# A change to a kernel

A Trainium2 kernel in raw Bass. Each change is traced through the code before it is run; then its result is given, and at the end why.

## The inputs

From the reference program:

~~~python
D_MODEL = 2048
BATCH = 1
SEQ = 256
DEPTH = 2
Q_BLOCK = 128
ROPE_THETA = 500000.0
ROPE_FRACTION_DENOM = 4
NORM_EPS = 1e-6
A_HEADS = 4
A_QK_DIM = 64
A_V_DIM = 128
B_HEADS = 4
B_HEAD_DIM = 128
IDX_HEADS = 8
IDX_DIM = 64
IDX_TOPK_MAX = 256
C_HEADS = 8
C_NOPE_DIM = 128
C_ROPE_DIM = 64
C_QK_DIM = C_NOPE_DIM + C_ROPE_DIM
C_V_DIM = 128
C_KV_RANK = 512
N_BRANCHES = 3
A_OUT = A_HEADS * A_V_DIM
B_OUT = B_HEADS * B_HEAD_DIM
C_OUT = C_HEADS * C_V_DIM
MIX_WIDTH = A_OUT + B_OUT + C_OUT
IN_WIDTHS = (
    A_HEADS * 2 * A_QK_DIM,
    A_HEADS * 2 * A_QK_DIM,
    A_OUT,
    B_HEADS * B_HEAD_DIM,
    B_HEAD_DIM,
    B_HEAD_DIM,
    IDX_HEADS * IDX_DIM,
    IDX_DIM,
    IDX_HEADS,
    C_HEADS * C_QK_DIM,
    C_KV_RANK,
    C_ROPE_DIM,
    N_BRANCHES * D_MODEL,
)
IN_WIDTH = sum(IN_WIDTHS)
D_FF = ((8 * D_MODEL + 3 * 256 - 1) // (3 * 256)) * 256
kernel_name = 'hybrid_gated_diff_dsa_mla_block'
_drawn_inputs = setup_inputs
def setup_inputs(seed: int = 0) -> dict:
    key = jax.random.key(seed)
    ks = jax.random.split(key, 20)
    def nrm(k, shape, scale):
        return jax.random.normal(k, shape, jnp.float32) * scale
    def gain(k, n):
        return 1.0 + 0.02 * jax.random.normal(k, (DEPTH, n), jnp.float32)
    return {
        'x': nrm(ks[0], (BATCH, SEQ, D_MODEL), 1.0),
        'attn_norm': gain(ks[1], D_MODEL),
        'w_in': nrm(ks[2], (DEPTH, D_MODEL, IN_WIDTH), D_MODEL ** -0.5),
        'a_q_norm': gain(ks[3], A_QK_DIM),
        'a_k_norm': gain(ks[4], A_QK_DIM),
        'a_lambda': nrm(ks[5], (DEPTH, 4, A_QK_DIM), 0.1),
        'a_sub_norm': gain(ks[6], A_V_DIM),
        'b_q_norm': gain(ks[7], B_HEAD_DIM),
        'b_k_norm': gain(ks[8], B_HEAD_DIM),
        'idx_k_norm': gain(ks[9], IDX_DIM),
        'c_q_norm': gain(ks[10], C_QK_DIM),
        'c_kv_norm': gain(ks[11], C_KV_RANK),
        'w_kv_b': nrm(ks[12], (DEPTH, C_KV_RANK, C_HEADS * (C_NOPE_DIM + C_V_DIM)), C_KV_RANK ** -0.5),
        'c_k_norm': gain(ks[13], C_QK_DIM),
        'w_branch': nrm(ks[14], (DEPTH, MIX_WIDTH, D_MODEL), MIX_WIDTH ** -0.5),
        'w_out': nrm(ks[15], (DEPTH, D_MODEL, D_MODEL), D_MODEL ** -0.5),
        'ffn_norm': gain(ks[16], D_MODEL),
        'w_gate_up': nrm(ks[17], (DEPTH, D_MODEL, 2 * D_FF), D_MODEL ** -0.5),
        'w_down': nrm(ks[18], (DEPTH, D_FF, D_MODEL), D_FF ** -0.5),
    }
def setup_inputs(seed=0):
    import zlib
    import numpy as np
    out = dict(_drawn_inputs(seed))
    spreads = {}
    factors = {'attn_norm': 3.419,
     'a_q_norm': 8.0,
     'a_k_norm': 8.0,
     'a_sub_norm': 7.711,
     'b_q_norm': 8.0,
     'b_k_norm': 8.0,
     'idx_k_norm': 6.831,
     'c_q_norm': 8.0,
     'c_kv_norm': 8.0,
     'c_k_norm': 8.0,
     'ffn_norm': 2.701}
    for name, (base, spread) in spreads.items():
        noise = np.random.default_rng([zlib.crc32(name.encode()), seed]).standard_normal(out[name].shape)
        drawn = base * np.exp(spread * noise) if base else spread * noise
        out[name] = __import__('jax').numpy.asarray(drawn.astype(out[name].dtype))
    for name, factor in factors.items():
        out[name] = (out[name] * factor).astype(out[name].dtype)
    return out
~~~

## The kernel

This version passes the check below. Parts that the changes do not touch are left out, as marked.

~~~python
import math
from contextlib import ExitStack, contextmanager
import numpy as np
import concourse.bass as bass
from concourse import mybir
from concourse.alu_op_type import AluOpType as ALU
F32 = mybir.dt.float32
F32R = mybir.dt.float32r
ACT = mybir.ActivationFunctionType
AX = mybir.AxisListType.X
ds = bass.ds
P = 128
SEQ, D, DEPTH = 256, 2048, 2
NT = SEQ // P
KT = D // P
A_HEADS, A_QK, A_V = 4, 64, 128
B_HEADS, B_DIM = 4, 128
I_HEADS, I_DIM = 8, 64
C_HEADS, C_NOPE, C_ROPE, C_V, C_RANK = 8, 128, 64, 128, 512
# ... lines 20 to 23 left out
D_FF = ((8 * D + 3 * 256 - 1) // (3 * 256)) * 256
W_COLS = [2 * A_HEADS * A_QK, 2 * A_HEADS * A_QK, A_HEADS * A_V, B_HEADS * B_DIM, B_DIM, B_DIM,
          I_HEADS * I_DIM, I_DIM, I_HEADS, C_HEADS * C_QK, C_RANK, C_ROPE]
AQ, AK, AV, BQ, BK, BV, IQ, IK, IW, CQ, CKV, CKR, GATES = [sum(W_COLS[:n]) for n in range(len(W_COLS) + 1)]
N = 512
KU = 2
RING = 4
UB = 8
PC = GATES // 10
PROJ1, PROJ2 = 6, 4
NG = 3 * D // N
NC = D // N
NF = D_FF // N
B_A = PROJ1 + PROJ2
B_KV = B_A + A_HEADS
B_C = B_KV + 1
B_BR = B_C + C_HEADS
B_OUT = B_BR + NC
B_FF = B_OUT + NC
B_DN = B_FF + 2 * NF
BLOCKS = B_DN + NF
assert PC * 10 == GATES and PC <= N and C_HEADS + A_HEADS == NG and NF % 2 == 1
G_A, G_KV, G_C, ACT_GROUPS = B_A, B_A + A_HEADS, B_A + A_HEADS + NC, B_A + NG + NC
V_OUT, V_FF, V_DN, DVE_GROUPS = 3 * NC, 4 * NC, 4 * NC + 2 * NF, 5 * NC + 2 * NF
CREDIT = 3
ROOTS = 5
KEYS = 3 * P
SEG = [(0, P), (P, 3 * P)]
NEG = -3e38
TAKEN = float(np.float32(-3.4e38))
ROT = {"a": A_QK // 4, "b": B_DIM // 4, "c": C_ROPE}
ROPE_AT = {"a": 0, "b": 2 * ROT["a"], "c": 2 * (ROT["a"] + ROT["b"])}
ROPE_W = 2 * sum(ROT.values())
GAINS = [("a_q_norm", A_QK), ("a_q_norm", A_QK), ("a_k_norm", A_QK), ("a_k_norm", A_QK), ("a_sub_norm", A_V),
         ("b_q_norm", B_DIM), ("b_k_norm", B_DIM), ("idx_k_norm", I_DIM), ("c_q_norm", C_QK), ("c_k_norm", C_QK)]
GA, _, _, _, GSUB, GBQ, GBK, GIK, GCQ, GCK, G_W = [sum(w for _, w in GAINS[:n]) for n in range(len(GAINS) + 1)]
# ... lines 60 to 68 left out
class Steps:
    def __init__(self, eng, sem, mark):
        self.eng, self.sem, self.mark, self.base, self.n = eng, sem, mark, 0, 0
    def hold(self):
        self.eng.sem_inc(self.mark, 1)
    def __call__(self, ins, wait=True):
# ... lines 75 to 79 left out
    def turn(self, i, count, stride):
        base, n = self.base, self.n
        self.base, self.n = base + n + i * stride, 0
        yield
        assert 0 < self.n < stride, (self.n, stride)
        self.eng.sem_inc(self.sem, stride - self.n)
        self.base, self.n = base, n + count * stride
def hybrid_trunk(nc, x, attn_norm, w_in, a_q_norm, a_k_norm, a_lambda, a_sub_norm, b_q_norm, b_k_norm,
                 idx_k_norm, c_q_norm, c_kv_norm, w_kv_b, c_k_norm, w_branch, w_out, ffn_norm,
                 w_gate_up, w_down, rope_tab, out):
    gain_of = dict(a_q_norm=a_q_norm, a_k_norm=a_k_norm, a_sub_norm=a_sub_norm, b_q_norm=b_q_norm,
                   b_k_norm=b_k_norm, idx_k_norm=idx_k_norm, c_q_norm=c_q_norm, c_k_norm=c_k_norm)
    gate_store = nc.dram_tensor("gate_store", (DEPTH * NG, P, NT * N), F32, kind="Internal").ap()
    with ExitStack() as ctx:
# ... lines 94 to 97 left out
        acc = ctx.enter_context(nc.psum_tensor("acc", [P, 8, 512], F32))
        xs = sb("xs", [P, NT, D])
        opa = [sb("opa_hi", [P, KT, SEQ], F32R), sb("opa_lo", [P, KT, SEQ], F32R)]
        opb = [sb("opb_hi", [P, KT, SEQ], F32R), sb("opb_lo", [P, KT, SEQ], F32R)]
        raw = sb("w_raw", [P, RING, KU, N])
        w_hi = sb("w_hi", [P, RING, KU, N], F32R)
        w_lo = sb("w_lo", [P, RING, KU, N], F32R)
# ... lines 105 to 110 left out
        gains = sb("gains", [P, G_W])
# ... lines 112 to 115 left out
        stats = sb("stats", [P, 48])
# ... lines 117 to 119 left out
        root_sb = sb("root_sb", [P, 48])
# ... lines 121 to 129 left out
        proj = arena[:, 0:NT * GATES].rearrange("p (t n) -> p t n", t=NT)
# ... lines 131 to 135 left out
        hid_t = arena[:, 0:4 * NF * SEQ].rearrange("p (k s) -> p k s", k=4 * NF)
        lamb = small[:, 3840:4096].rearrange("p (f d) -> p f d", f=4)
# ... lines 138 to 155 left out
        raw_landed = [sem(f"raw_landed{s}") for s in range(RING)]
        hi_ready, unit_done = sem("hi_ready"), sem("unit_done")
        lo_ready = sem("lo_ready")
        act_emptied, dve_emptied = sem("act_emptied"), sem("dve_emptied")
        const_landed, gains_landed = sem("const_landed"), sem("gains_landed")
        stored = [sem(f"stored{j}") for j in range(NC)]
        x_ready = [sem(f"x_ready{j}") for j in range(NC)]
        rope_landed = sem("rope_landed")
        pool_const, gcol_t, gains_free = sem("pool_const"), sem("gcol_t"), sem("gains_free")
# ... lines 165 to 167 left out
        gnow_ready = sem("gnow_ready")
        x_t, x_hi, x_lo = sem("x_t"), sem("x_hi"), sem("x_lo")
# ... lines 170 to 175 left out
        head = {h: {n: sem(f"{h}_{n}") for n in ("staged", "qk_t", "qk_sb", "scored", "maxed", "exped", "p_ready",
# ... lines 177 to 180 left out
        sig_ready, h_t, h_sb, jit_hi, jit_lo = (sem("sig_ready"), sem("h_t"), sem("h_sb"), sem("jit_hi"), sem("jit_lo"))
        block = ctx.enter_context(nc.Block())
        def units(l, blk):
            return l * (BLOCKS * UB) + blk * UB
        def lo_count(n, m):
            return n + (m + 1 + RING)
        def bank(pair, t=None, n=N):
            return acc[:, 2 * pair:2 * pair + 2, 0:n] if t is None else acc[:, 2 * pair + t, 0:n]
        @block.sync
        def _(sp):
            def weights(w, k_units):
                return w.rearrange("l (u k p) n -> p (l u) k n", k=KU, p=P), k_units
            win, wkv, wbr, wout, wgu, wdn = (weights(w_in, UB), weights(w_kv_b, 2), weights(w_branch, UB),
                                             weights(w_out, UB), weights(w_gate_up, UB), weights(w_down, 2 * NF))
            def unit(n, m, w, l, u, col, width=N):
                slot = m % RING
# ... lines 197 to 236 stand in the diff
            for j in range(NC):
                sp.wait_ge(x_ready[j], 16 * (DEPTH + 1))
                sp.dma_start(out_rows[:, :, j * N:(j + 1) * N], xs[:, :, j * N:(j + 1) * N]).then_inc(stored[j], 16)
            for j in range(NC):
                sp.wait_ge(stored[j], 16)
        @block.gpsimd
        def _(pool):
            pool.memset(ident[:, :], 0.0).then_inc(pool_const, 1)
            pool.memset(causal[:, :], 0.0).then_inc(pool_const, 1)
            pool.memset(raw[:, :, :, PC:N], 0.0).then_inc(pool_const, 1)
            pool.sem_inc(lo_ready, RING)
            pool.wait_ge(pool_const, 3)
            pool.affine_select(out=ident[:, :], in_=ident[:, :], compare_op=ALU.not_equal, fill=1.0, base=0,
                               pattern=[[-1, P]], channel_multiplier=1).then_inc(pool_const, 1)
            for b in (0, 2):
                d = causal[:, b * P:(b + 1) * P]
                pool.affine_select(out=d, in_=d, compare_op=ALU.is_ge, fill=NEG, base=0,
                                   pattern=[[-1, P]], channel_multiplier=1).then_inc(pool_const, 1)
        @block.tensor
# ... lines 256 to 268 stand in the diff
                    if need:
                        need(m)
                    unit(n, m0 + m, op, KU * m, pair, m == 0, m == UB - 1, width)
                    if m in after:
                        after[m]()
            def rows_to_cols(b0, rows, tiles=4):
                for k in range(tiles):
                    for t in range(NT):
                        at = k * SEQ + t * P
                        mm = pe.transpose(acc[:, b0 + at // 512, at % 512:at % 512 + P],
                                          rows[:, t, k * P:(k + 1) * P], ident[:, :])
                return mm
            def scores(out, q, k, done):
                for j in range(len(q)):
                    pe.matmul(out[:, 0:P], q[j][:, 0:P], k[j][:, 0:P], start=(j == 0), stop=(j == len(q) - 1))
                for j in range(len(q)):
                    mm = pe.matmul(out[:, P:KEYS], q[j][:, P:SEQ], k[j], start=(j == 0), stop=(j == len(q) - 1))
                if done is not None:
                    mm.then_inc(done, 1)
            def probs_t(b, e, done):
                for j in range(3):
                    mm = pe.transpose(acc[:, b, j * P:(j + 1) * P], e[:, j * P:(j + 1) * P], ident[:, :])
                mm.then_inc(done, 1)
            def out_t(b, v, pt, done):
                pe.matmul(acc[:, b, 0:SEQ], v[:, 0], pt[:, 0:SEQ], start=True, stop=False)
                pe.matmul(acc[:, b, P:SEQ], v[:, 1], pt[:, SEQ:KEYS], start=False, stop=True).then_inc(done, 1)
            pe.wait_ge(pool_const, 6)
# ... lines 296 to 316 stand in the diff
                    h = l * PROJ2 + i * 2
                    for e in range(2):
                        pe.wait_ge(act_emptied, g + (e + 1))
                        last = i * 2 + e == PROJ2 - 1
                        def ckv_cols():
                            pe.wait_ge(act_emptied, l * ACT_GROUPS + (2 + PROJ1 + 2))
                            pe.wait_ge(i_sb, h + e)
                            rows_to_cols(4, proj[:, :, CKV:CKV + C_RANK]).then_inc(ckv_t, 1)
                        def pair_t():
# ... lines 326 to 328 left out
                            for t in range(NT):
                                pe.transpose(acc[:, 4, t * P:(t + 1) * P], bq_rows[:, t], ident[:, :])
                                pe.transpose(acc[:, 4, SEQ + t * P:SEQ + (t + 1) * P], ik_rows[:, t], ident[:, :])
                                mm = pe.transpose(acc[:, 5, t * P:(t + 1) * P], proj[:, t, BK:BK + P], ident[:, :])
                            mm.then_inc(i_t, 1)
# ... lines 334 to 341 left out
                with pe.Fori(0, A_HEADS // 2) as i:
# ... lines 343 to 345 left out
                    for e in range(2):
                        pe.wait_ge(act_emptied, g + (e + 1))
                        def a_t():
                            pe.wait_ge(A["staged"], h + (e + 1))
                            for m in range(2):
                                for t in range(NT):
                                    mm = pe.transpose(acc[:, 4, m * SEQ + t * P:m * SEQ + (t + 1) * P],
                                                      qk_rows[:, m, t], ident[:, :])
                            mm.then_inc(A["qk_t"], 1)
# ... lines 355 to 373 left out
                for j in range(NC):
                    pe.wait_ge(act_emptied, l * ACT_GROUPS + (G_KV + j + 1))
                    if j == NC - 1:
                        pe.wait_ge(A["o_out"], (l + 1) * A_HEADS + 1)
# ... lines 378 to 380 left out
                with pe.Fori(0, C_HEADS // 2) as i:
# ... lines 382 to 385 left out
                    for e in range(2):
                        pe.wait_ge(act_emptied, g + (e + 1))
                        def c_t():
# ... lines 389 to 392 left out
                            for b, rows in ((4, q_rows), (5, k_rows)):
                                for j in range(2):
                                    for t in range(NT):
                                        mm = pe.transpose(acc[0:half, b, j * SEQ + t * P:j * SEQ + (t + 1) * P],
# ... lines 397 to 410 left out
                        def b_t():
                            pe.wait_ge(B["staged"], hb + 1)
                            for t in range(NT):
                                mm = pe.transpose(acc[:, 5, t * P:(t + 1) * P], bq_rows[:, t], ident[:, :])
# ... lines 415 to 428 left out
                def branches(n, j, after):
                    for r, (pair, k0, us) in enumerate(((0, 4, (0, 1)), (3, 8, (2, 3, 4, 5)), (1, 0, (6, 7)))):
                        pe.wait_ge(dve_emptied, l * DVE_GROUPS + j * 3 + (r + 1))
                        if after is first_chunk:
                            if r == 0:
                                pe.wait_ge(act_emptied, l * ACT_GROUPS + (ACT_GROUPS - 1 + 2))
                                pe.wait_ge(B["o_out"], (l + 1) * B_HEADS + 1)
                            if r == 2:
                                pe.wait_ge(act_emptied, (l + 1) * ACT_GROUPS + 2)
                                pe.wait_ge(ao_lo, l + 1)
                            if r == 1:
                                pe.wait_ge(C["o_out"], (l + 1) * C_HEADS + 1)
# ... lines 441 to 444 left out
                def ao_cols():
                    pe.wait_ge(ao_rows, l + 1)
                    rows_to_cols(4, proj[:, :, 0:A_HEADS * A_V]).then_inc(ao_t, 1)
                first_chunk = {2: ao_cols}
                branches(units(l, B_BR), 0, first_chunk)
                with pe.Fori(1, NC) as j:
                    n = pe.snap(units(l, B_BR) + j * UB)
                    def merged_rolled():
                        pe.wait_ge(m_rows, l * NC + j)
                        pe.wait_ge(m_lo, l * NC + j)
                        rows_to_cols(4, nat).then_inc(m_t, 1)
                    branches(n, j, {1: merged_rolled})
                def x_cols(j):
                    pe.wait_ge(dve_emptied, l * DVE_GROUPS + (CREDIT + V_OUT + j + 1))
                    pe.wait_ge(x_lo, l * (2 * NC) + (NC + j))
                    rows_to_cols(4, xs[:, :, j * N:(j + 1) * N]).then_inc(x_t, 1)
                for j in range(NC):
                    pe.wait_ge(dve_emptied, l * DVE_GROUPS + (CREDIT + (V_OUT - 3 + j if j < 2 else V_OUT + j - 2) + 1))
                    def last_merged():
                        pe.wait_ge(m_rows, l * NC + NC)
                        pe.wait_ge(m_lo, l * NC + NC)
                        rows_to_cols(4, nat).then_inc(m_t, 1)
# ... lines 467 to 471 left out
                    def next_x():
# ... lines 473 to 476 left out
                def hidden_t(j):
                    pe.wait_ge(dve_emptied, l * DVE_GROUPS + (j * 2 + (CREDIT + V_FF + 2)))
                    pe.wait_ge(h_sb, l * NF + j + 1)
                    rows_to_cols(4, nat).then_inc(h_t, 1)
# ... lines 481 to 485 left out
                for e in range(2):
                    pe.wait_ge(dve_emptied, l * DVE_GROUPS + (CREDIT + V_FF + e - 1))
                    whole(units(l, B_FF), e * UB, opb, e, {1: lambda: x_cols(NC - 1)} if e == 0 else {}, N,
                          need_ff if e == 0 else None)
                with pe.Fori(1, NF) as j:
                    n = pe.snap(units(l, B_FF) + j * (2 * UB))
                    for e in range(2):
                        pe.wait_ge(dve_emptied, l * DVE_GROUPS + j * 2 + (CREDIT + V_FF + e - 1))
                        if e == 0:
                            whole(n, 0, opb, 0, {1: lambda: hidden_t(j - 1)})
                        else:
                            whole(n, UB, opb, 1, {})
                def down(n, m0, kk, value, first, last, after={}):
                    pe.wait_ge(jit_lo, value)
                    for c in range(NC):
                        if first and c < 2:
                            pe.wait_ge(dve_emptied, l * DVE_GROUPS + (CREDIT + V_DN + c - 1))
                        if first and c == 2:
                            pe.wait_ge(h_sb, l * NF + (NF + 1))
                        for u in range(2):
                            unit(n, m0 + 2 * c + u, opa, 4 * (kk % 2) + KU * u, c, first and u == 0, last and u == 1)
                            if 2 * c + u in after:
                                after[2 * c + u]()
                down(units(l, B_DN), 0, 0, l * NF + 1, True, False, {1: lambda: hidden_t(NF - 1)})
                with pe.Fori(0, (NF - 3) // 2) as i:
# ... lines 511 to 518 stand in the diff
                return act.activation(out, in_, ACT.Copy, scale=scale)
            def hi(n, nq, m):
                s = m % RING
                act.wait_ge(raw_landed[s], nq + 16 * (m // RING + 1))
                act.wait_ge(unit_done, n + (m + 1))
                copy(w_hi[:, s], raw[:, s]).then_inc(hi_ready, 1)
            def through(n, nq, m0, after, units_=UB):
                for m in range(UB):
                    if m < units_:
                        hi(n, nq, m0 + m + RING)
                    if m in after:
                        after[m](n)
# ... lines 531 to 535 left out
            def done(n, m):
                act.wait_ge(unit_done, n + (RING + m + 1))
            def root(value, v, r):
                act.wait_ge(var_ready, value)
                act.activation(r, v, ACT.Sqrt).then_inc(root_ready, 1)
            def split_hi(value, t_sem, dst, b0, gain, h_sem):
                act.wait_ge(t_sem, value)
                src = acc[:, b0:b0 + 2, :].rearrange("p b (k s) -> p (b k) s", s=SEQ)
                if gain is None:
                    copy(dst, src).then_inc(h_sem, 1)
                    return
# ... lines 547 to 592 stand in the diff
                        through(n, nq, e * UB, {7: lambda n: leave_proj(n, e * UB + 7, e, i * (2 * PC) + e * PC)})
                root(l * ROOTS + 2, stats[:, 0:44], root_sb[:, 0:44])
                for i in range(PROJ2 // 2):
                    n, nq = bases(l, PROJ1 + i * 2)
                    h = l * PROJ2 + i * 2
                    for e in range(2):
                        def pair_sb(n):
                            act.wait_ge(i_t, h + (e + 1))
                            copy(q_t, acc[:, 4, :])
                            copy(bk_t[:, :], acc[:, 5, 0:SEQ]).then_inc(i_sb, 1)
# ... lines 603 to 614 left out
                def save_gate(n, m, e, value, chunk, saved):
# ... lines 616 to 619 left out
                    ins.then_inc(act_emptied, 1)
                    act.wait_ge(act_emptied, value)
# ... lines 622 to 631 left out
                with act.Fori(0, A_HEADS // 2) as i:
                    n, nq = bases(l, B_A, i, 2)
                    h = act.snap(l * A_HEADS + i * 2)
                    for e in range(2):
                        def a_qk_sb(n):
                            act.wait_ge(A["qk_t"], h + (e + 1))
                            copy(q_t, acc[:, 4, :]).then_inc(A["qk_sb"], 1)
                        def a_p_sb(n):
                            act.wait_ge(A["p_t"], h + (e + 1))
                            copy(p_t[:, 0], acc[:, 4, 0:KEYS]).then_inc(A["p_sb"], 1)
# ... lines 642 to 654 left out
                def leave_kv(m):
                    j = m // 2
                    done(n, m)
                    copy(kv_rows[:, :, j * N:(j + 1) * N], bank(j % 2)).then_inc(act_emptied, 1)
# ... lines 659 to 728 left out
                def load_c(n):
                    act.wait_ge(C["o_out"], (l + 1) * C_HEADS + 1)
# ... lines 731 to 765 left out
                def sigmoids(n, m, value):
                    done(n, m)
                    act.wait_ge(dve_emptied, value)
# ... lines 769 to 778 left out
                def first_sig(n):
                    act.wait_ge(rx_ready, l * 2 + 2)
                    sigmoids(n, UB - 1, l * DVE_GROUPS + (CREDIT + V_FF))
                through(n, nq, 0, {1: lambda n: x_hi_of(NC - 1), 4: first_ffn, 7: first_sig})
                through(n, nq, UB, {})
                with act.Fori(1, NF - 1) as j:
                    n, nq = bases(l, B_FF, j, 2)
                    through(n, nq, 0, {1: lambda n: hidden_sb(l * NF + j, j - 1),
                                       7: lambda n: sigmoids(n, UB - 1, l * DVE_GROUPS + j * 2 + (CREDIT + V_FF))})
                    through(n, nq, UB, {})
                def jit(value, kk, slot):
                    act.wait_ge(h_sb, value)
                    copy(opa[0][:, 4 * slot:4 * slot + 4], hid_t[:, ds(kk * 4, 4)]).then_inc(jit_hi, 1)
                n, nq = bases(l, B_FF + 2 * (NF - 1))
                through(n, nq, 0, {1: lambda n: hidden_sb(l * NF + NF - 1, NF - 2), 4: lambda n: jit(l * NF + 2, 0, 0),
                                   7: lambda n: sigmoids(n, UB - 1, l * DVE_GROUPS + (2 * (NF - 1) + CREDIT + V_FF))})
                n, nq = bases(l, B_DN - 1)
                through(n, nq, 0, {4: lambda n: jit(l * NF + 3, 1, 1)})
                n, nq = bases(l, B_DN)
                through(n, nq, 0, {1: lambda n: hidden_sb(l * NF + NF, NF - 1)})
                with act.Fori(0, (NF - 3) // 2) as i:
                    n, nq = bases(l, B_DN + 1, i, 2)
                    for e in range(2):
                        through(n, nq, e * UB, {1: lambda n: jit(l * NF + i * 2 + (e + 4), i * 2 + (e + 2), e)})
# ... lines 803 to 807 left out
        def _(dve):
            step = Steps(dve, dve_step, dve_mark)
            def wait(s, v):
                dve.wait_ge(s, v)
            def tt(out, a, b, op):
                return dve.tensor_tensor(out, a, b, op)
# ... lines 814 to 837 left out
            def reciprocal_roots(value, a, b, out, ready):
# ... lines 839 to 844 left out
                tt(out, y, z, ALU.mult).then_inc(ready, 1)
            def chunk_squares(j):
                v = tmp[:, 0:NT * N].rearrange("p (t n) -> p t n", t=NT)
                c = xs[:, :, j * N:(j + 1) * N]
                step(tt(v, c, c, ALU.mult))
                step(dve.tensor_reduce(xsq[:, :, j], v, AX, ALU.add))
            def row_factors(l, which, value):
                step(dve.tensor_reduce(stats[:, 0:NT], xsq[:, :, :], AX, ALU.add))
                mean(0, NT, D).then_inc(var_ready, 1)
                wait(var_ready, value)
                reciprocal_roots(value, 0, NT, rx[:, 2 * which:2 * which + 2], rx_ready)
                wait(rx_ready, l * 2 + which + 1)
            def split_lo(value, h_sem, hi_, lo_, b0, gain_, l_sem):
                wait(h_sem, value)
                src = acc[:, b0:b0 + 2, :].rearrange("p b (k s) -> p (b k) s", s=SEQ)
                if gain_ is None:
                    tt(lo_, src, hi_.bitcast(F32), ALU.subtract).then_inc(l_sem, 1)
# ... lines 862 to 866 left out
            def softmax_in(S, value, b0, maps, scale, mask):
                m0, m1 = maps[0], maps[-1] + 1
# ... lines 869 to 885 left out
            def lo(n, m):
                s = m % RING
                wait(hi_ready, n + (m + 1))
                tt(w_lo[:, s], raw[:, s], w_hi[:, s].bitcast(F32), ALU.subtract).then_inc(lo_ready, 1)
            def through(n, m0, after, units_=UB, before={}):
                for m in range(UB):
                    for f in before.get(m, ()):
                        f()
                    if m < units_:
                        lo(n, m0 + m + RING)
                    for f in after.get(m, ()):
                        f()
# ... lines 898 to 901 left out
            dve.sem_inc(dve_emptied, CREDIT)
            dve.sem_inc(gains_free, 1)
            dve.sem_inc(i_summed, 1)
            dve.sem_inc(head["a"]["o_out"], 1)
            dve.sem_inc(head["b"]["o_out"], 1)
            dve.sem_inc(head["c"]["o_out"], 1)
            dve.sem_inc(gate_saved, 16)
            wait(gcol_t, 1)
# ... lines 910 to 925 stand in the diff
                    dots = tmp[:, 0:2 * A_QK].rearrange("p (f d) -> p f d", f=2)
                    step(tt(dots, lamb[:, 0::2], lamb[:, 1::2], ALU.mult))
                    dve.tensor_reduce(lam[:, 0:2], dots, AX, ALU.add).then_inc(lam_dots, 1)
                    step(dve.tensor_scalar(gains[:, GSUB:GSUB + A_V], gains[:, GSUB:GSUB + A_V],
                                           laminit[:, ds(l, 1), 1:2].rearrange("p a b -> p (a b)"), None, ALU.mult))
                def projected(block):
                    wait(act_emptied, l * ACT_GROUPS + (2 + block + 1))
                s_a = stats[:, 0:32].rearrange("p (t h) -> p t h", t=NT)
# ... lines 934 to 943 stand in the diff
                    1: [lambda: projected_squares(BK, proj[:, :, BQ:BK], 4, stats[:, 34:42].rearrange("p (t h) -> p t h", t=NT)),
                        lambda: projected_squares(BV, proj[:, :, BK:BV], 1, stats[:, 42:44].rearrange("p (t h) -> p t h", t=NT))]})
                projected(PROJ1 - 1)
                squares(heads(proj[:, :, IK:IW], 1), stats[:, 32:34].rearrange("p (t h) -> p t h", t=NT))
                step(mean(0, 34, A_QK))
                mean(34, 44, B_DIM).then_inc(var_ready, 1)
                wait(var_ready, l * ROOTS + 2)
# ... lines 951 to 981 left out
                for i in range(PROJ2):
                    n = units(l, PROJ1 + i)
                    def stage_pair():
                        dve.tensor_copy(bq_rows, proj[:, :, ds(IQ + i * P, P)]).then_inc(i_staged, 1)
# ... lines 986 to 992 left out
                    def pair_sums():
                        wait(i_relu, l * PROJ2 + i + 1)
# ... lines 995 to 1002 left out
                        wait(i_summed, l * PROJ2 + i + 2)
# ... lines 1004 to 1081 left out
                with dve.Fori(0, C_HEADS // 2) as i, step.turn(i, C_HEADS // 2, 64):
# ... lines 1083 to 1097 left out
                    def out_lo(S, value, b, kt):
                        wait(S["o_hi"], value)
                        at = ds(kt, 1)
# ... lines 1101 to 1124 left out
                wait(var_ready, l * ROOTS + 4)
# ... lines 1126 to 1130 left out
                dve.sem_inc(gains_free, 1)
                dve.sem_inc(ao_rows, 1)
                m_ = nat[:, :, :]
                def merge_part(j, n, e0, r, piece):
                    pair, last = ((0, 1), (3, 5), (1, 7))[r]
                    wait(unit_done, n + (RING + last + 1))
                    wait(gate_open, l * (NC * 3) + j * 3 + (r + 1))
                    gate = gates[:, ds(piece, 1)].rearrange("p k (t n) -> p (k t) n", t=NT)
                    tt(t_row if r else m_, bank(pair), gate, ALU.mult).then_inc(dve_emptied, 1)
                    wait(dve_emptied, e0 + (CREDIT + r + 1))
                    if r == 1:
                        step(tt(m_, m_, t_row, ALU.add))
                    if r == 2:
                        tt(m_, m_, t_row, ALU.add).then_inc(m_rows, 1)
# ... lines 1145 to 1157 left out
                def x_chunk(j):
                    wait(unit_done, units(l, B_OUT + j) + (RING + UB))
                    c = slice(j * N, (j + 1) * N)
                    tt(xs[:, :, c], xs[:, :, c], bank(j % 2), ALU.add).then_inc(dve_emptied, 1)
                    wait(dve_emptied, l * DVE_GROUPS + (CREDIT + V_OUT + j + 1))
# ... lines 1163 to 1170 left out
                def gate_part(j):
                    wait(sig_ready, l * NF + j + 1)
# ... lines 1173 to 1177 left out
                    ins.then_inc(dve_emptied, 1)
                    wait(dve_emptied, l * DVE_GROUPS + j * 2 + (CREDIT + V_FF + 1))
                def up_part(j, n):
                    wait(unit_done, n + (RING + 2 * UB))
                    wait(h_sb, l * NF + j + 1)
                    for t in range(NT):
                        ins = dve.scalar_tensor_tensor(nat[:, t], bank(1, t), rx[:, 2 + t:3 + t], gg[:, t],
                                                       ALU.mult, ALU.mult)
                        if t == 0:
                            step(ins, False)
                    ins.then_inc(dve_emptied, 1)
                def jit(value, kk, slot):
                    wait(jit_hi, value)
                    s = slice(4 * slot, 4 * slot + 4)
                    tt(opa[1][:, s], hid_t[:, ds(kk * 4, 4)], opa[0][:, s].bitcast(F32), ALU.subtract).then_inc(jit_lo, 1)
                n = units(l, B_FF)
                through(n, 0, {2: [lambda: x_chunk_lo(NC - 1)], 3: [lambda: chunk_squares(NC - 1)],
                               4: [lambda: row_factors(l, 1, l * ROOTS + 5)]})
                through(n, UB, {1: [lambda: gate_part(0)], 7: [lambda: up_part(0, n)]})
                with dve.Fori(1, NF - 1) as j, step.turn(j - 1, NF - 2, 16):
                    n = dve.snap(units(l, B_FF) + j * (2 * UB))
                    through(n, 0, {})
                    through(n, UB, {1: [lambda: gate_part(j)], 7: [lambda: up_part(j, n)]})
                n = units(l, B_FF + 2 * (NF - 1))
                through(n, 0, {5: [lambda: jit(l * NF + 1, 0, 0)]})
                through(n, UB, {1: [lambda: gate_part(NF - 1)], 5: [lambda: jit(l * NF + 2, 1, 1)],
                                7: [lambda: up_part(NF - 1, n)]})
                through(units(l, B_DN), 0, {
                    3: [lambda: dve.tensor_copy(gnow[:, 0:KT], gcol[:, ds(l * KT + KT, KT)]).then_inc(gnow_ready, 1)]})
                with dve.Fori(0, (NF - 3) // 2) as i:
                    n = dve.snap(units(l, B_DN + 1) + i * (2 * UB))
# ... lines 1209 to 1221 stand in the diff
def kernel(**inputs):
    import numpy as _np
    import concourse.bacc as _bacc
    from concourse import mybir as _mybir
    from concourse.bass_utils import run_bass_kernel_spmd as _run
# ... lines 1227 to 1238 left out
~~~

## The check

Each version is built for the chip and then run in the instruction-level simulator with its race detector on. The run must end, and the outputs must be finite and agree with the reference within bounds. A version can fail by a data race, a semaphore race, a deadlock, NaN or inf, wrong values, a read of memory that it has not written, or a refusal by the build. The simulator fills memory that was never written with NaN and refuses most reads of bytes that still belong to an earlier tile. The race detector takes semaphore waits and drains, with what follows from them, as order. Queue order serves between TensorE's matmuls and transposes, except in the row-tile case below; on another engine it does not order a compute instruction's write after an earlier compute instruction's read, whatever the distance. It also counts as data races, when nothing orders them, two engines on one PSUM bank and 32-partition quadrant, reads included; two matmuls from different row tiles of one tiling mode into one bank and quadrant; and two Pool instructions in which different Q7 cores both read or both write the same 16 partitions, the cores being counted from each operand's start partition. A wait on an engine's compute instruction covers its earlier compute instructions. Most reads of SBUF or PSUM bytes last written under another tensor's name are refused, padding included.

## Change 1, to the kernel above

~~~diff
--- before.py
+++ after.py
@@ -197,40 +197,61 @@
                 sp.wait_ge(lo_ready, lo_count(n, m - RING))
                 view, per = w
                 sp.dma_start(raw[:, slot:slot + 1, :, 0:width],
-                             view[:, ds(l * per + u, 1), :, ds(col, width)]).then_inc(raw_landed[slot], 16)
-            with sp.Fori(0, DEPTH) as l:
-                with sp.Fori(0, PROJ1) as c:
-                    n = sp.snap(units(l, 0) + c * UB)
+                             view[:, l * per + u:l * per + u + 1, :, col:col + width]).then_inc(raw_landed[slot], 16)
+            def load_x(j):
+                sp.dma_start(xs[:, :, j * N:(j + 1) * N], x_rows[:, :, j * N:(j + 1) * N]).then_inc(x_ready[j], 16)
+            def load_gain(l, i):
+                at, (name, width) = sum(w for _, w in GAINS[:i]), GAINS[i]
+                sp.dma_start(gains[:, at:at + width],
+                             gain_of[name][l:l + 1, :].to_broadcast([P, width])).then_inc(gains_landed, 16)
+            def load_lambda(l):
+                sp.dma_start(lamb, a_lambda.rearrange("l f d -> l (f d)")[l:l + 1, :].to_broadcast([P, 4 * A_QK])
+                             .rearrange("p (f d) -> p f d", f=4)).then_inc(gains_landed, 16)
+            x_rows = x.rearrange("a (t p) n -> p (a t) n", p=P)
+            for l in range(DEPTH):
+                for m in range(UB):
+                    if l == 0 and m < NC:
+                        load_x(m)
+                    unit(units(l, 0), m, win, l, m, 0, PC)
+                sp.wait_ge(gains_free, l + 1)
+                for m in range(UB):
+                    unit(units(l, 1), m, win, l, m, PC, PC)
+                    for i in range(2 * m, min(2 * m + 2, len(GAINS))):
+                        load_gain(l, i)
+                    if m == UB - 1:
+                        load_lambda(l)
+                for c in range(2, PROJ1):
+                    n = units(l, 0) + c * UB
                     for m in range(UB):
                         unit(n, m, win, l, m, c * PC, PC)
-                with sp.Fori(0, PROJ2) as c:
-                    n = sp.snap(units(l, PROJ1) + c * UB)
+                for c in range(0, PROJ2):
+                    n = units(l, PROJ1) + c * UB
                     for m in range(UB):
                         unit(n, m, win, l, m, (PROJ1 + PROJ2 - 1) * PC - c * PC, PC)
-                with sp.Fori(0, A_HEADS) as c:
-                    n = sp.snap(units(l, B_A) + c * UB)
+                for c in range(0, A_HEADS):
+                    n = units(l, B_A) + c * UB
                     for m in range(UB):
                         unit(n, m, win, l, m, GATES + c * N)
                 for m in range(UB):
                     unit(units(l, B_KV), m, wkv, l, m % 2, (m // 2) * N)
-                with sp.Fori(0, C_HEADS) as c:
-                    n = sp.snap(units(l, B_C) + c * UB)
+                for c in range(0, C_HEADS):
+                    n = units(l, B_C) + c * UB
                     for m in range(UB):
                         unit(n, m, win, l, m, GATES + A_HEADS * N + c * N)
-                with sp.Fori(0, NC) as c:
-                    n = sp.snap(units(l, B_BR) + c * UB)
+                for c in range(0, NC):
+                    n = units(l, B_BR) + c * UB
                     for m, u in enumerate((2, 3, 4, 5, 6, 7, 0, 1)):
                         unit(n, m, wbr, l, u, c * N)
-                with sp.Fori(0, NC) as c:
-                    n = sp.snap(units(l, B_OUT) + c * UB)
+                for c in range(0, NC):
+                    n = units(l, B_OUT) + c * UB
                     for m in range(UB):
                         unit(n, m, wout, l, m, c * N)
-                with sp.Fori(0, NF) as c:
-                    n = sp.snap(units(l, B_FF) + c * (2 * UB))
+                for c in range(0, NF):
+                    n = units(l, B_FF) + c * (2 * UB)
                     for m in range(2 * UB):
                         unit(n, m, wgu, l, m % UB, c * N + (m // UB) * D_FF)
-                with sp.Fori(0, NF) as c:
-                    n = sp.snap(units(l, B_DN) + c * UB)
+                for c in range(0, NF):
+                    n = units(l, B_DN) + c * UB
                     for m in range(UB):
                         unit(n, m, wdn, l, c * 2 + m % 2, (m // 2) * N)
             out_rows = out.rearrange("a (t p) n -> p (a t) n", p=P)
@@ -256,13 +277,17 @@
         def _(pe):
             def unit(n, m, op, kt, pair, first, last, width=N):
                 s = m % RING
-                pe.wait_ge(lo_ready, lo_count(n, m))
-                passes = [(op[0], w_hi), (op[0], w_lo), (op[1], w_hi)]
+                pe.wait_ge(hi_ready, n + (m + 1))
                 for k in range(KU):
                     for t in range(NT):
-                        for j, (a, w) in enumerate(passes):
-                            mm = pe.matmul(bank(pair, t, width), a[:, kt + k, t * P:(t + 1) * P], w[:, s, k, 0:width],
-                                           start=(first and k == 0 and j == 0), stop=(last and k == KU - 1 and j == 2))
+                        for j in range(2):
+                            pe.matmul(bank(pair, t, width), op[j][:, kt + k, t * P:(t + 1) * P], w_hi[:, s, k, 0:width],
+                                      start=(first and k == 0 and j == 0), stop=False)
+                pe.wait_ge(lo_ready, lo_count(n, m))
+                for k in range(KU):
+                    for t in range(NT):
+                        mm = pe.matmul(bank(pair, t, width), op[0][:, kt + k, t * P:(t + 1) * P], w_lo[:, s, k, 0:width],
+                                       start=False, stop=(last and k == KU - 1))
                 mm.then_inc(unit_done, 1)
             def whole(n, m0, op, pair, after, width=N, need=None):
                 for m in range(UB):
@@ -296,21 +321,28 @@
             pe.wait_ge(const_landed, 16 * 3)
             pe.transpose(acc[:, 7, 0:72], small[0:72, 0:P], ident[0:72, 0:72]).then_inc(gcol_t, 1)
             pe.sem_inc(unit_done, RING)
-            with pe.Fori(0, DEPTH) as l:
-                for j in range(NC):
-                    pe.wait_ge(x_ready[j], l * 16 + 16)
-                    if j == NC - 1:
-                        pe.wait_ge(gnow_ready, 1)
-                    rows_to_cols(2 * j, xs[:, :, j * N:(j + 1) * N]).then_inc(x_t, 1)
+            def first_x_cols(l, j):
+                pe.wait_ge(x_ready[j], l * 16 + 16)
+                rows_to_cols(2 * j, xs[:, :, j * N:(j + 1) * N]).then_inc(x_t, 1)
+            for l in range(DEPTH):
                 def need_x(m):
                     if m % 2 == 0:
                         pe.wait_ge(x_lo, l * (2 * NC) + (m // 2 + 1))
-                with pe.Fori(0, PROJ1 // 2) as i:
+                if l == 0:
+                    first_x_cols(0, 0)
+                    first_x_cols(0, 1)
+                    pe.wait_ge(gnow_ready, 1)
+                rest = {0: lambda: first_x_cols(0, 2), 2: lambda: first_x_cols(0, 3)} if l == 0 else \
+                    {1: lambda: first_x_cols(l, 3)}
+                for e in range(2):
+                    pe.wait_ge(act_emptied, l * ACT_GROUPS + (e + 1))
+                    whole(units(l, 0), e * UB, opa, e, rest if e == 0 else {}, PC, need_x if e == 0 else None)
+                with pe.Fori(1, PROJ1 // 2) as i:
                     n = pe.snap(units(l, 0) + i * (2 * UB))
                     g = pe.snap(l * ACT_GROUPS + i * 2)
                     for e in range(2):
                         pe.wait_ge(act_emptied, g + (e + 1))
-                        whole(n, e * UB, opa, e, {}, PC, need_x)
+                        whole(n, e * UB, opa, e, {}, PC)
                 for i in range(PROJ2 // 2):
                     n = units(l, PROJ1 + i * 2)
                     g = l * ACT_GROUPS + PROJ1 + i * 2
@@ -511,8 +543,11 @@
                     n = pe.snap(units(l, B_DN + 1) + i * (2 * UB))
                     for e in range(2):
                         down(n, e * UB, 1 + e, l * NF + i * 2 + (e + 2), False, False)
+                next_x = {4: lambda: first_x_cols(l + 1, 0), 5: lambda: first_x_cols(l + 1, 1),
+                          7: lambda: first_x_cols(l + 1, 2)}
                 for e in range(2):
-                    down(units(l, BLOCKS - 2 + e), 0, 1 + e, l * NF + (NF - 1 + e), False, e == 1)
+                    down(units(l, BLOCKS - 2 + e), 0, 1 + e, l * NF + (NF - 1 + e), False, e == 1,
+                         next_x if e == 1 and l + 1 < DEPTH else {})
         @block.scalar
         def _(act):
             def copy(out, in_, scale=1.0):
@@ -547,46 +582,44 @@
                 for k in range(4):
                     ins = copy(dst[:, k], src[:, k], gain[:, k:k + 1])
                 ins.then_inc(h_sem, 1)
-            def load_gains(l):
-                at = 0
-                for name, width in GAINS:
-                    act.dma_start(gains[:, at:at + width],
-                                  gain_of[name][ds(l, 1), :].to_broadcast([P, width])).then_inc(gains_landed, 16)
-                    at += width
-                act.dma_start(lamb, a_lambda.rearrange("l f d -> l (f d)")[ds(l, 1), :].to_broadcast([P, 4 * A_QK])
-                              .rearrange("p (f d) -> p f d", f=4)).then_inc(gains_landed, 16)
             row = 0
             for g in (attn_norm, ffn_norm, c_kv_norm):
                 rows = g.rearrange("l (k p) -> (l k) p", p=P)
                 act.dma_start(small[row:row + rows.shape[0], 0:P], rows).then_inc(const_landed, 16)
                 row += rows.shape[0]
-            x_rows = x.rearrange("a (t p) n -> p (a t) n", p=P)
-            for j in range(NC):
-                act.dma_start(xs[:, :, j * N:(j + 1) * N], x_rows[:, :, j * N:(j + 1) * N]).then_inc(x_ready[j], 16)
             act.dma_start(rope_sb[:, :, :], rope_tab.rearrange("(t p) n -> p t n", p=P)).then_inc(rope_landed, 16)
             act.sem_inc(act_emptied, 2)
             act.wait_ge(pool_const, 6)
             act.sem_inc(m_lo, 1)
             act.sem_inc(h_sb, 1)
-            with act.Fori(0, DEPTH) as l:
+            for l in range(DEPTH):
                 n, nq = bases(l, 0)
-                for j in range(NC):
-                    hi(n, nq, j)
-                    if j == 0:
-                        act.wait_ge(gnow_ready, l + 1)
+                def first_x_hi(j):
                     split_hi(l * (2 * NC) + (j + 1), x_t, opa[0][:, 4 * j:4 * j + 4], 2 * j,
                              gnow[:, 4 * j:4 * j + 4], x_hi)
-                act.wait_ge(gains_free, l + 1)
-                load_gains(l)
+                hi(n, nq, 0)
+                act.wait_ge(gnow_ready, l + 1)
+                first_x_hi(0)
+                hi(n, nq, 1)
+                first_x_hi(1)
+                hi(n, nq, 2)
+                if l == 0:
+                    first_x_hi(2)
+                    hi(n, nq, 3)
+                    first_x_hi(3)
+                else:
+                    hi(n, nq, 3)
+                    first_x_hi(2)
                 def leave_proj(n, m, pair, col):
                     done(n, m)
                     act.wait_ge(rx_ready, l * 2 + 1)
                     for t in range(NT):
                         ins = copy(proj[:, t, ds(col, PC)], bank(pair, t, PC), rx[:, t:t + 1])
                     ins.then_inc(act_emptied, 1)
-                through(n, nq, 0, {5: lambda n: root(l * ROOTS + 1, stats[:, 0:2], root_sb[:, 0:2]),
-                                   7: lambda n: leave_proj(n, 7, 0, 0)})
-                through(n, nq, UB, {7: lambda n: leave_proj(n, UB + 7, 1, PC)})
+                through(n, nq, 0, {1: lambda n: first_x_hi(3)} if l else {})
+                through(n, nq, UB, {0: lambda n: root(l * ROOTS + 1, stats[:, 0:2], root_sb[:, 0:2]),
+                                    2: lambda n: leave_proj(n, 7, 0, 0),
+                                    7: lambda n: leave_proj(n, UB + 7, 1, PC)})
                 with act.Fori(1, PROJ1 // 2) as i:
                     n, nq = bases(l, 0, i, 2)
                     for e in range(2):
@@ -910,16 +943,34 @@
             step(dve.tensor_copy(gcol[:, :], acc[:, 7, 0:72]))
             dve.tensor_copy(gnow[:, 0:KT], gcol[:, 0:KT]).then_inc(gnow_ready, 1)
             wait(pool_const, 6)
-            LAYER = 1500
-            step.hold()
-            with dve.Fori(0, DEPTH) as l, step.turn(l, DEPTH, LAYER):
+            def x_done(l, j):
+                wait(unit_done, units(l, BLOCKS - 1) + (RING + 2 * j + 2))
+                c = slice(j * N, (j + 1) * N)
+                tt(xs[:, :, c], xs[:, :, c], bank(j), ALU.add).then_inc(dve_emptied, 1)
+                wait(dve_emptied, l * DVE_GROUPS + (CREDIT + V_DN + j + 1))
+                dve.sem_inc(x_ready[j], 16)
+            for l in range(DEPTH):
                 A, B, C = head["a"], head["b"], head["c"]
                 step(dve.tensor_copy(gnow[:, KT:2 * KT], gcol[:, ds(l * KT + DEPTH * KT, KT)]), False)
                 step(dve.tensor_copy(gnow[:, 2 * KT:], gcol[:, ds(l * 4 + 2 * DEPTH * KT, 4)]))
-                for j in range(NC):
-                    lo(units(l, 0), j)
+                def first_x_lo(j):
                     split_lo(l * (2 * NC) + (j + 1), x_hi, opa[0][:, 4 * j:4 * j + 4], opa[1][:, 4 * j:4 * j + 4],
                              2 * j, gnow[:, 4 * j:4 * j + 4], x_lo)
+                lo(units(l, 0), 0)
+                first_x_lo(0)
+                if l:
+                    x_done(l - 1, 2)
+                lo(units(l, 0), 1)
+                first_x_lo(1)
+                lo(units(l, 0), 2)
+                if l:
+                    x_done(l - 1, 3)
+                    lo(units(l, 0), 3)
+                    first_x_lo(2)
+                else:
+                    first_x_lo(2)
+                    lo(units(l, 0), 3)
+                    first_x_lo(3)
                 def lambdas():
                     wait(gains_landed, (l + 1) * (16 * (len(GAINS) + 1)))
                     wait(rope_landed, 16)
@@ -934,10 +985,11 @@
                 def projected_squares(col, src, h, dst):
                     projected(col // PC)
                     squares(heads(src, h), dst)
-                through(units(l, 0), 0, {j: [lambda j=j: chunk_squares(j)] for j in range(NC)} |
-                        {5: [lambda: row_factors(l, 0, l * ROOTS + 1)]})
-                through(units(l, 1), 0, {0: [lambdas]})
-                through(units(l, 2), 0, {1: [lambda: projected_squares(AK, proj[:, :, AQ:AK], 8, s_a[:, :, 0:8])]})
+                through(units(l, 0), 0, {2 * j + 1: [lambda j=j: chunk_squares(j)] for j in range(NC)}, UB,
+                        {2: [lambda: first_x_lo(3)]} if l else {})
+                through(units(l, 1), 0, {0: [lambda: row_factors(l, 0, l * ROOTS + 1)]})
+                through(units(l, 2), 0, {0: [lambdas],
+                                         1: [lambda: projected_squares(AK, proj[:, :, AQ:AK], 8, s_a[:, :, 0:8])]})
                 through(units(l, 3), 0, {1: [lambda: projected_squares(AV, proj[:, :, AK:AV], 8, s_a[:, :, 8:16])]})
                 through(units(l, 4), 0, {})
                 through(units(l, 5), 0, {
@@ -1209,13 +1261,10 @@
                     for e in range(2):
                         through(n, e * UB, {2: [lambda: jit(l * NF + i * 2 + (e + 3), i * 2 + (e + 2), e)]})
                 through(units(l, BLOCKS - 2), 0, {2: [lambda: jit(l * NF + NF, NF - 1, 0)]})
-                def x_done(j):
-                    wait(unit_done, units(l, BLOCKS - 1) + (RING + 2 * j + 2))
-                    c = slice(j * N, (j + 1) * N)
-                    tt(xs[:, :, c], xs[:, :, c], bank(j), ALU.add).then_inc(dve_emptied, 1)
-                    wait(dve_emptied, l * DVE_GROUPS + (CREDIT + V_DN + j + 1))
-                    dve.sem_inc(x_ready[j], 16)
-                through(units(l, BLOCKS - 1), 0, {2 * j + 1: [lambda j=j: x_done(j)] for j in range(NC)}, UB - RING)
+                tail = {1: [lambda: x_done(l, 0)], 3: [lambda: x_done(l, 1)]}
+                if l == DEPTH - 1:
+                    tail |= {5: [lambda: x_done(l, 2)], 7: [lambda: x_done(l, 3)]}
+                through(units(l, BLOCKS - 1), 0, tail, UB - RING)
 _INS = ['x', 'attn_norm', 'w_in', 'a_q_norm', 'a_k_norm', 'a_lambda', 'a_sub_norm', 'b_q_norm', 'b_k_norm',
         'idx_k_norm', 'c_q_norm', 'c_kv_norm', 'w_kv_b', 'c_k_norm', 'w_branch', 'w_out', 'ffn_norm',
         'w_gate_up', 'w_down']
~~~

### Trace

1. The diff, in order.
- SP `unit`: int slices; SP loops unrolled; SP takes over the `xs`, `gains` and `lamb` DMAs, waiting on `gains_free`.
- PE `unit`: `w_hi` passes after `hi_ready`, `w_lo` pass after `lo_ready`.
- PE layer start: `first_x_cols` writes banks 2j, 2j+1 and increments `x_t`; in layer 1, chunks 0, 1, 2 move into the last `down` of layer 0.
- ACT: DMAs removed; `first_x_hi` writes `opa[0][:, 4j:4j+4]`; `root` and `leave_proj(n, 7, 0, 0)` move into block 1.
- DVE: outer Fori, `step.hold` and `step.turn` removed; `first_x_lo` interleaved; `x_done(l-1, 2)` and `x_done(l-1, 3)` move into the next layer; `row_factors` and `lambdas` move later.

2. Sizes. D_FF = ((16384 + 767) // 768) * 256 = 22 * 256 = 5632, so NF = 11. UB = 8, RING = 4, NC = 4. `unit_done` starts at 4.

3. PE `unit`. Can `w_hi[s]` be overwritten between the two passes? `hi` waits `unit_done` ≥ n + (m + 1), which is unit m-4 complete, and the increment sits on the last `w_lo` matmul. The start flag falls on k = 0, j = 0 once per bank t, and every later matmul accumulates. Queue order serves between these TensorE matmuls. This part holds.

4. SP DMAs. `gains_landed` gets 10 + 1 DMAs per layer, 176. DVE waits (l+1)*176 at block 2, which needs every one of them. The lambda DMA follows block 1 unit 7, whose SP wait is for `lo` of block 1 unit 3, so DVE at block 2 does not have to be reached first: no cycle. `x_ready[j]` goes 16 (DMA), 32, 48, and the final wait 16 * 3 matches.

5. Layer 0 start. Bank 7 holds the gcol transpose until DVE copies it; PE waits `gnow_ready` ≥ 1 before unit 0, and chunk 3 (banks 6, 7) is transposed only after unit 2. Unit 0 writes banks 0 and 1 after `x_lo` ≥ 1, so both readers of chunk 0 have finished. ACT order: hi 0, x 0, hi 1, x 1, hi 2, x 2, hi 3, x 3. x 2 needs the transposes after unit 0, and x 3 those after unit 2, which needs hi 2, lo 2 and `x_lo` ≥ 2. All are available; layer 0 starts.

6. Moved statistics. `row_factors` at block 1 m = 0 increments `var_ready` after lo 12; ACT reaches `root` after hi 12. `leave_proj` for pair 0 follows at m = 2, and block 2 on PE waits for it. `lambdas` leaves a `tensor_reduce` reading `tmp`, but the following `step(dve.tensor_scalar(...))` is waited and covers that read before the block 2 `squares` write. These close.

7. Layer boundary, semaphores. PE in the last block of layer 0: after unit 4 `first_x_cols(1, 0)` waits `x_ready[0]` ≥ 32, from `x_done(0, 0)` after unit 1. After unit 5, chunk 1 needs `x_done(0, 1)`, after unit 3. After unit 7, chunk 2 needs `x_done(0, 2)`, which DVE runs after `lo(units(1,0), 0)` and `first_x_lo(0)`. ACT `hi(n, nq, 0)` for layer 1 needs `unit_done` ≥ n + 1, that is 4 + (n - 3): units up to n - 4, unit 4 of the last block. `first_x_hi(0)` needs `x_t` ≥ 9, given by chunk 0's transposes after unit 4. So the chain moves without a cycle. Banks are safe too: each chunk's bank pair is rewritten only after `x_done` read it.

8. The same boundary, SBUF. Which part of `opa` does the last block still read? `down(units(l, BLOCKS - 2 + e), 0, 1 + e, ...)` with e = 1 gives kk = 2. Inside, `unit(n, m0 + 2 * c + u, opa, 4 * (kk % 2) + KU * u, c, ...)` gives kt = 0 for u = 0 and kt = 2 for u = 1. With k in 0..1, units 0 to 7 read `opa[0]` and `opa[1]` at columns 0..3. DVE's `jit(l * NF + NF, NF - 1, 0)` fills slot 0, columns 0:4, which agrees.

9. What does ACT write there? `first_x_hi(0)` is `split_hi(8 + 1, x_t, opa[0][:, 0:4], 0, gnow[:, 0:4], x_hi)`. Its waits, with those before it in ACT order: `raw_landed`, `unit_done` through unit 4, `gnow_ready` ≥ 2, `x_t` ≥ 9. None covers units 5, 6 or 7. On PE, unit 5 comes after the transposes of chunk 0; it waits only for `hi_ready` and `lo_ready` of its weights. Its matmuls read `opa[0][:, 2:4]` while ACT is released by `x_t` to write `opa[0][:, 0:4]`. Units 6 and 7 read columns 0..3 afterwards.

10. Could another wait delay ACT until unit 7? hi 1 (unit 5), hi 2 (unit 6) and hi 3 (unit 7) all stand after `first_x_hi(0)` in ACT's order. In the old code `hi(n, nq, j)` for j = 0 likewise allowed unit 4, but `x_t` came from transposes queued after all of `down`, so it covered unit 7. Moving the transposes between the units removes that cover. Engines order across only by semaphores, as the Trainium skill's architecture overview says, so nothing orders this pair.

11. The low half. `first_x_lo(0)` writes `opa[1][:, 0:4]` after `x_hi` ≥ 9, which follows from step 9. Units 5 to 7 read `opa[1]` at j = 1 in `unit`. The DVE write is also unordered with them. Further, unit 7 cannot be waited for: DVE's wait for it, `x_done(0, 3)`, comes after `first_x_lo(0)`. Chunk 1 writes columns 4:8, slot 1, last read in block BLOCKS - 2, so it is safe.

12. Remaining places. In layer 1 chunk 3 is transposed after unit 1 of block 0, ACT takes it after hi 5, DVE before lo 6, and `need_x(6)` waits for it: no cycle. The bodies of `Steps.__call__` and `bases` are left out, so the removed `hold` and int arguments cannot be judged.

13. Weighing. The missing order between units 5 to 7 of the last `down` in layer 0 and the layer 1 writes of `opa[..][:, 0:4]` holds on every schedule, since no semaphore links them. The values may also come out wrong, with normalised x in place of hidden activations, but the detector meets the unordered access first. The forecast is a data race on `opa_hi`, then `opa_lo`.

Verdict before the run: it fails with a data race (chance of passing: 4 in 100).

### Result

The version failed with a data race.

~~~text
RaceCondition: Single-core race (core 0)
WRITE(opa_hi) without proper synchronization with prior op READ(opa_hi) which is PE instruction #6594, but this WRITE is only synchronized with PE instructions through #6585.
Prior Instruction I-5941 :  PE Matmult wait:S[lo_ready]>=514 out=[dt.float32@acc_set+2048:[[4096, 128], [1, 512]]] in=[dt.float32r@w_lo_set+1024:[[4096, 128], [1, 512]], dt.float32r@opa_hi_set+512:[[4096, 128], [1, 128]]] start_tensor_calc=False stop_tensor_calc=False tile_size=(128, 128) tile_position=(0, 0) 
Current Instruction I-11392 : ACT Activation out=[dt.float32r@opa_hi_set+512:[[4096, 128], [1, 256]]] in=[dt.float32@acc_set+512:[[4096, 128], [1, 256]], 0, dt.float32@gnow_set+2:[[36, 128], [1, 1]], 0] func=ActivationFunctionType.Copy 
~~~

## Trying a fix

Steps 9 and 11 found it. `lo_ready` >= 514 = 504 + 5 + 1 + 4 marks unit 5 of block 63, reading `opa_hi` at +512, column 2; the ACT write at +512 is `first_x_hi(0)`, k = 2. ACT must wait for unit 7; the DVE write follows through `x_hi`.

~~~diff
--- before.py
+++ after.py
@@ -600,4 +600,5 @@
                 hi(n, nq, 0)
                 act.wait_ge(gnow_ready, l + 1)
+                done(n, -1)
                 first_x_hi(0)
                 hi(n, nq, 1)
~~~

`done(n, -1)` waits for `unit_done` >= n + RING, unit 7 of the previous layer; in layer 0 the initial 4 satisfies it. PE reaches unit 7 with weights already made and with `x_done(0, 0)` and `x_done(0, 1)`, none of which needs the held write, so no cycle arises. `x_hi` carries the order to `opa_lo`. The remaining risk is a second race in layer 1, where the left-out lines cannot be checked. Chance of passing: 88 in 100.

The patched version passed the check.

The run confirms that waiting for unit 7 removes the reported race and that the new wait closes no cycle; the patched version was not run on a chip. The patch cures the fault. It gives up any overlap of `first_x_hi(0)` with units 5 to 7. In queue order it also holds back `hi` 1 and 2, which need only units 5 and 6, and chunk 1, whose columns 4 to 7 needed no such wait; `hi` 3 waits for unit 7 by itself.

## Why change 1 failed

The deciding rule is that engines are ordered only by semaphores. It comes from the Trainium skill's architecture overview. A semaphore raised in the middle of a block covers PE only up to that point. Before the change the transposes came after the whole block, so `x_t` covered all its reads. A chip would be exposed too: later matmuls could read x times its gain instead of hidden activations (not run).

The trace in hindsight. The forecast was right. Steps 8 to 10 decided it, and they hold. One phrase of step 13 is false: what ACT writes there is not normalised x but x times the `gnow` gain, since `leave_proj` applies the row factor `rx` only when it copies the product out of PSUM. Step 11's "unit 7 cannot be waited for" is false as well: `x_done(0, 3)` only reads unit 7's result, and PE needs nothing from `first_x_lo(0)` to finish that unit. The patched version waits for it on ACT and passes. Neither slip touches the forecast. The `opa_lo` hazard of step 11 was not reported by the run; in the patched version `x_hi` carries the new wait to the DVE write. The pass settles, for the simulator, the closures of steps 3 to 7 and the doubt in step 12 over the left-out bodies of `Steps.__call__` and `bases`.

To carry over. When transposes whose semaphore releases another engine are moved into the middle of a matmul block, list the operand columns the remaining units still read, and check that the released writer's columns are disjoint or covered by a wait that stands before the write.
